# A change to a kernel

A Trainium2 kernel in raw Bass. Each change is traced through the code before it is run; then its result is given, and at the end why.

## The inputs

From the reference program:

~~~python
D_MODEL = 1024
BATCH = 1
SEQ = 128
DEPTH = 2
DEC_BATCH = 1
DEC_SEQ = 512
PAST_LEN = 128
GRID_W = 64
HEAD_DIM = 64
H_NA = 6
H_DN = 4
H_DF = 6
W_NA = H_NA * HEAD_DIM
W_DN = H_DN * HEAD_DIM
W_DF = H_DF * HEAD_DIM
DF_QK = HEAD_DIM // 2
WIN_R = 8
WIN_C = 16
QCB = 16
KCB = 32
CONV_K = 5
CHUNK = 64
Q_BLOCK = 128
D_FF = 2816
N_EXPERTS = 8
TOP_K = 2
MOE_FF = 1408
N_DENSE = (DEPTH + 1) // 2
N_MOE = DEPTH // 2
ALPHA = (2 * DEPTH) ** 0.25
BETA_INIT = (8 * DEPTH) ** -0.25
LN_EPS = 1e-5
RMS_EPS = 1e-6
ROPE_BASE = 10000.0
NEG_INF = -1e30
PROJ_SIZES = (W_NA, W_NA, W_NA, 3 * W_DN, W_DN, 2 * H_DN, 2 * H_DN, W_DF, W_DF, W_DF)
P_IN = 3 * W_NA + 4 * W_DN + 4 * H_DN + 3 * W_DF
kernel_name = 'hybrid_natten_deltanet_diffattn_step'
~~~

The reference program's inputs, by name, type and shape:

~~~text
x_prompt: float32 [1, 128, 1024]
x_sample: float32 [1, 512, 1024]
cache_na_k: float32 [1, 2, 128, 6, 64]
cache_na_v: float32 [1, 2, 128, 6, 64]
cache_df_k: float32 [1, 2, 128, 6, 64]
cache_df_v: float32 [1, 2, 128, 6, 64]
state_dn: float32 [1, 2, 2, 4, 64, 64]
c: float32 [1, 1024]
c_ctx: float32 [1024]
ada_w: float32 [2, 1024, 6144]
ada_b: float32 [2, 6144]
w_in: float32 [2, 1024, 3344]
conv_dn: float32 [2, 5, 768]
a_log_dn: float32 [2, 2, 4]
dt_bias_dn: float32 [2, 2, 4]
onorm_dn: float32 [2, 64]
rpb_na: float32 [2, 6, 15, 31]
lambda_df: float32 [2, 4, 32]
subln_df: float32 [2, 64]
w_out: float32 [2, 1024, 1024]
ln1_g: float32 [2, 1024]
ln1_b: float32 [2, 1024]
ln2_g: float32 [2, 1024]
ln2_b: float32 [2, 1024]
ffn_w_gate: float32 [1, 1024, 2816]
ffn_w_up: float32 [1, 1024, 2816]
ffn_w_down: float32 [1, 2816, 1024]
router_w: float32 [1, 1024, 8]
router_b: float32 [1, 8]
moe_w_gate: float32 [1, 8, 1024, 1408]
moe_w_up: float32 [1, 8, 1024, 1408]
moe_w_down: float32 [1, 8, 1408, 1024]
~~~

## The kernel

This version passes the check below. Parts that the changes do not touch are left out, as marked.

~~~python
import math
from contextlib import ExitStack
import numpy as np
import concourse.bass as bass
from concourse import mybir
ALU = mybir.AluOpType
ACT = mybir.ActivationFunctionType
F32 = mybir.dt.float32
U32 = mybir.dt.uint32
AX = mybir.AxisListType
P = 128
D = 1024
KD = D // P
TILES = 5
TOK = TILES * P
HALF = TOK // 2
DEPTH = 2
HD = 64
H_NA, H_DN, H_DF = 6, 4, 6
W_NA, W_DN, W_DF = H_NA * HD, H_DN * HD, H_DF * HD
DFQ = HD // 2
GRID_W, ROWS = 64, 8
WIN_R, WIN_C = 8, 16
CONV_K = 5
UNIT_FF = 1408
UF = UNIT_FF // P
DENSE_UNITS, EXPERTS = 2, 8
MORE_UNITS = EXPERTS - DENSE_UNITS
ALPHA = (2 * DEPTH) ** 0.25
LN_EPS, RMS_EPS = 1e-5, 1e-6
NEG = -1e30
BANK = 512
ADA_LOADS = 6 * D // P // 2
FEAT_TILES = 18
FEAT_LOADS = FEAT_TILES // 2
TOKM_LOADS = 4
OUT_LOADS = 4
FIRST_FEAT = ADA_LOADS
FIRST_TOKM = FIRST_FEAT + FEAT_LOADS
FIRST_OUT = FIRST_TOKM + TOKM_LOADS
LOADS = FIRST_OUT + OUT_LOADS
RING = 4
RING_W = 2 * KD * P
FIXED_IN_SLOT = [sum((i + 3) % RING == s for i in range(LOADS)) for s in range(RING)]
UNIT_IN_SLOT = [len(range(s, UF, RING)) for s in range(RING)]
C_ID, C_UP, C_LO, C_ONE, C_BLK = (P * i for i in range(5))
C_KEEP = 5 * P
C_LEV = C_KEEP
NLEV = 7
C_ROPE = C_LEV + 2 * NLEV * P
C_BIAS = C_ROPE + P + 2 * 512
SHIFT_W = 63 + P
C_IOTA = C_BIAS + SHIFT_W + GRID_W
C_ALL = C_IOTA + EXPERTS
PR_SUB, PR_ON = 0, HD
PR_ALOG, PR_DTB = 2 * HD, 2 * HD + 8
PR_LAM = PR_DTB + 8
PR_RB = PR_LAM + 4 * DFQ
PR_ADAB = PR_RB + EXPERTS
PR_CONV = PR_ADAB + 6 * KD
PR_SC = PR_CONV + 6 * CONV_K
PR_RW = PR_SC + 4
PR_WAB = PR_RW + KD * EXPERTS
PR_ALL = PR_WAB + KD * 16
VT_W = 1040
NA_J = 14
UNITS_DN = 5
JOBS = TILES * (H_NA + H_DF)
SLOTS = 6
# ... lines 70 to 103 left out
    def __init__(self, eng, sem, per_layer, layer):
        self.eng, self.sem, self.per_layer, self.layer, self.n = eng, sem, per_layer, layer, 0
    def mark(self, ins):
        ins.then_inc(self.sem, 1)
        self.n += 1
        return self.n
    def after(self, n):
        self.eng.wait_ge(self.sem, self.layer * self.per_layer + n)
    def __call__(self, ins):
        self.after(self.mark(ins))
def build(nc, links_per_layer, x_in, cond_in, const_in, par_in, ln_in, ada_in, feat_in, tokm_in, out_in,
# ... lines 115 to 117 left out
    with ExitStack() as ctx:
        arena = ctx.enter_context(nc.sbuf_tensor("arena", [P, 53200], F32))
        psum = ctx.enter_context(nc.psum_tensor("psum", [P, 8 * BANK], F32))
        used = [0]
        def take(n):
            at = used[0]
            used[0] += n
            assert used[0] <= 53200, used[0]
            return arena[:, at:at + n]
        def parts(region, *sizes):
            out, at = [], 0
            for n in sizes:
                out.append(region[:, at:at + n])
                at += n
            assert at <= region.shape[1], (at, region.shape)
            return out
        def bank(b, lo=0, hi=BANK):
            return psum[:, b * BANK + lo:b * BANK + hi]
        def heads(ap, n, w=HD):
            return ap.rearrange("p (h d) -> p h d", h=n)
        keep = take(C_KEEP)
        ident, upper, lower, ones, blocks = (keep[:, i * P:(i + 1) * P] for i in range(5))
        iota8 = take(EXPERTS)
        X = take(TILES * D)
# ... lines 142 to 146 left out
        gate = take(TILES * EXPERTS)
        misc = take(720)
        ring = take(RING * RING_W)
        slot = [ring[:, s * RING_W:(s + 1) * RING_W] for s in range(RING)]
        HTO = take(KD * TOK)
        HT = HTO.rearrange("p (k t) -> p k t", k=KD)
        O = HTO.rearrange("p (t d) -> p t d", t=TILES)
        R1 = take(FEAT_TILES * TOK + TILES * VT_W)
        FT = R1[:, 0:FEAT_TILES * TOK].rearrange("p (i t) -> p i t", i=FEAT_TILES)
        VT = R1[:, FEAT_TILES * TOK:].rearrange("p (t d) -> p t d", t=TILES)
        OT = R1[:, 0:KD * TOK].rearrange("p (k t) -> p k t", k=KD)
        hid_r, acc_r, silu_r = parts(R1, UF * TOK, TILES * D, 2 * TOK)
        HID = hid_r.rearrange("p (f t) -> p f t", f=UF)
        ACC = acc_r.rearrange("p (t d) -> p t d", t=TILES)
        SG = silu_r.rearrange("p (s t) -> p s t", s=2)
        R2 = take(UF * D)
        WD = R2.rearrange("p (f d) -> p f d", f=UF)
        RL = take(4 * D)
# ... lines 165 to 168 left out
        A, AQ, E, AS, XX, XT = (b.rearrange("p (d h j) -> p d h j", d=2, h=4) for b in (bA, bAQ, bE, bS, bX, bXT))
        KV = bKV.rearrange("p (t c) -> p t c", t=TILES)
# ... lines 171 to 180 left out
        (z, zr, za, sp, gg, beta, eg, tl, cd, egb) = parts(misc, *[TILES * 8] * 10)
# ... lines 182 to 185 left out
        unused = misc[:, 712:716]
        def sem(name):
            return ctx.enter_context(nc.semaphore(name))
# ... lines 189 to 194 left out
        s_ring = [sem(f"ring_in{i}") for i in range(RING)]
        s_wd = sem("down_in")
# ... lines 197 to 204 left out
        ring_used = sem("ring_used")
# ... lines 206 to 221 left out
        s_router = sem("router_done")
        s_g = sem("hidden_gate")
        s_u = sem("hidden_up")
        s_down = sem("down_done")
        s_scond = sem("cond_silu")
        a_link = sem("act_link")
        a_ht = sem("act_ht")
# ... lines 229 to 242 left out
        a_gb = sem("act_gate_rows")
        a_sg = sem("act_hidden_silu")
        a_gsil = sem("act_gate_silu")
# ... lines 246 to 249 left out
        v_ht = sem("vec_ht")
# ... lines 251 to 274 left out
        v_hid = sem("vec_hidden")
        v_acc = sem("vec_unit_added")
        v_x2 = sem("vec_x2")
# ... lines 278 to 282 left out
        g_st = sem("pool_state_zero")
        def units_before(l):
            return DENSE_UNITS * l
        def place(l, i):
            return LOADS * l + UF * units_before(l) + i
        def unit_place(l, u, f):
            return LOADS * (l + 1) + UF * (units_before(l) + u) + f
        def fixed_slot(i):
            return (i + 3) % RING
        def fixed_landed(l, i):
            s = fixed_slot(i)
            return s_ring[s], 16 * (FIXED_IN_SLOT[s] * l + UNIT_IN_SLOT[s] * units_before(l) + i // RING + 1)
        def unit_landed(l, u, f):
            s = f % RING
            return s_ring[s], 16 * (FIXED_IN_SLOT[s] * (l + 1) + UNIT_IN_SLOT[s] * (units_before(l) + u) + f // RING + 1)
        CREDIT = 3
        def mixed_before(l, more=0):
            return TILES * l + 1 + more
        def added(U, t=0):
            return TILES * U + t + 1
        def hidden(U, f=0):
            return UF * U + f + 1
        def carry(v):
            v.memset(unused[:, 0:1], 0.0)
# ... lines 307 to 317 left out
        def job_of(it):
            return max(n for n in range(JOBS) if first_item[n] <= it)
        biased_before = [sum(j[1] == "na" and j[0] > 0 for j in jobs[:n]) for n in range(len(jobs) + 1)]
        five_before = [sum(j[0] > 0 for j in jobs[:n]) for n in range(len(jobs) + 1)]
        N_BIASED, N_FIVE = biased_before[-1], five_before[-1]
        PROMPT_JOBS = H_NA + H_DF
        LAST_PROMPT_NA, LAST_PROMPT_DF = H_NA - 1, PROMPT_JOBS - 1
        SEGMENTS = ((0, PROMPT_JOBS), (PROMPT_JOBS, JOBS))
        DN_PE_N = 2 + 2 * (NLEV - 1) + 3
        DN_V = 4 + 2 * (NLEV - 1) + 3
        DN_A = 1 + (NLEV - 2) + 1
        DN_G = 6 + (NLEV - 1)
        block = ctx.enter_context(nc.Block())
        @block.sync
        def _(sp):
# ... lines 333 to 338 left out
            with sp.Fori(0, DEPTH) as l:
                def load(src, i):
                    sp.wait_ge(ring_used, place(l, i) + 1)
                    sp.dma_start(slot[fixed_slot(i)], src).then_inc(s_ring[fixed_slot(i)], 16)
# ... lines 343 to 381 left out
                sp.wait_ge(s_st_out, 128 * (l + 1))
                sp.dma_start(RL[:, 2 * D:4 * D], ln_in[l, 0]).then_inc(s_ln, 16)
                load(out_in[l, OUT_LOADS - 1], LOADS - 1)
                sp.wait_ge(v_x1, TILES * (l + 1))
                sp.dma_start(RL[:, 2 * D:4 * D], ln_in[l, 1]).then_inc(s_ln, 16)
                with sp.Fori(0, DENSE_UNITS + MORE_UNITS * l) as u:
                    for f in range(UF):
                        sp.wait_ge(ring_used, unit_place(l, u, f) + 1)
                        if f == RING:
                            sp.dma_start(R2, down_in[units_before(l) + u]).then_inc(s_wd, 16)
                        sp.dma_start(slot[f % RING], unit_in[units_before(l) + u, f]).then_inc(s_ring[f % RING], 16)
            sp.wait_ge(v_x2, mixed_before(DEPTH))
            sp.dma_start(y_prompt, xt[0]).then_inc(s_y_out, 16)
            for t in range(1, TILES):
# ... lines 396 to 400 left out
        def _(pe):
            pe.wait_ge(s_const, 32)
            pe.wait_ge(s_scond, 1)
            pe.matmul(bank(7, 0, 8), ident, ident[:, 0:8], start=True, stop=True).then_inc(ring_used, CREDIT)
            with pe.Fori(0, DEPTH) as l:
                with pe.Fori(0, ADA_LOADS // RING) as a:
# ... lines 407 to 418 left out
                def turn_input(second):
                    for k in range(KD):
                        if k >= 4:
                            pe.wait_ge(a_ht if k % 2 else v_ht, 16 * l + 8 * second + 2 * (k // 2 - 2) + 2)
                        b = 2 * (k % 4)
                        for t in range(1, TILES):
                            pe.transpose(bank(b, (t - 1) * P, t * P), xt[t][:, k * P:(k + 1) * P], ident)
                        pe.transpose(bank(b + 1, 0, P), xt[0][:, k * P:(k + 1) * P], ident).then_inc(s_tr, 1)
# ... lines 427 to 502 left out
                for n, tiles in enumerate(dn_units):
# ... lines 504 to 549 left out
                    S = states[0 if n == 0 else 1]
# ... lines 551 to 618 left out
                def turn_probs(j):
                    t, kind, h = jobs[j]
                    pr = prob[first_item[j] % SLOTS]
                    pe.wait_ge(v_p, JOBS * l + j + 1)
                    if j >= 1:
                        pe.wait_ge(a_pt, JOBS * l + j)
                    for s in range(1 if t == 0 else TILES):
                        if s == 4:
                            pe.wait_ge(v_o, JOBS * l + j)
                        dst = bank(6, s * P, (s + 1) * P) if s < 4 else bank(7, 0, P)
                        mm = pe.matmul(dst, pr[:, s * P:(s + 1) * P], ident, start=True, stop=True)
                    mm.then_inc(s_pt, 1)
# ... lines 631 to 663 left out
                def gate_rows(second):
                    for c in range(2):
                        for g in range(2):
                            for j in range(4):
                                k = 4 * g + j
                                m = 2 * (KD * (5 if second else 2) + k) + c
                                mm = pe.matmul(bank(4 + 2 * c + g, j * P, (j + 1) * P), mod[:, m:m + 1].broadcast_to([P, P]),
                                               ident, start=True, stop=True)
                            mm.then_inc(s_gb, 1)
                gate_rows(0)
                pe.wait_ge(a_ot, 10 * (l + 1))
                for n in range(20):
# ... lines 676 to 681 left out
                    for k in range(KD):
                        mm = pe.matmul(bank(n % 4, 0, 256), OT[:, k, t * P:(t + 1) * P], w[:, k, :],
                                       start=(k == 0), stop=(k == KD - 1))
                        if k == 0 and t == 0 and c:
                            mm.then_inc(ring_used, 1)
                    mm.then_inc(s_o, 1)
                pe.wait_ge(v_x1, TILES * (l + 1))
                pe.wait_ge(a_gb, 8 * l + 4)
                turn_input(1)
                pe.wait_ge(v_ht, 16 * (l + 1))
                pe.wait_ge(a_ht, 16 * (l + 1))
                for t in range(TILES):
                    for k in range(KD):
# ... lines 695 to 697 left out
                        if k == 0 and t == 0:
                            mm.then_inc(ring_used, 1)
                mm.then_inc(s_router, 1)
                gate_rows(1)
                with pe.Fori(0, DENSE_UNITS + MORE_UNITS * l) as u:
                    U = units_before(l) + u
                    for f in range(UF):
                        b = 4 * (f % 2)
                        pe.wait_ge(*unit_landed(l, u, f))
                        if f == 0:
                            pe.wait_ge(v_rt, l + 1)
                            pe.wait_ge(a_gb, 8 * (l + 1))
                            pe.wait_ge(v_acc, added(U))
                        if f >= 2:
                            pe.wait_ge(v_hid, hidden(U, f - 1))
                        w = slot[f % RING].rearrange("p (i k f) -> p i k f", i=2, k=KD)
                        for i in range(2):
                            for k in range(KD):
                                for g in range(2):
                                    mm = pe.matmul(bank(b + 2 * i + g, 0, HALF), w[:, i, k, :],
                                                   HT[:, k, g * HALF:(g + 1) * HALF], start=(k == 0), stop=(k == KD - 1))
                                    if i == 0 and k == 0 and g == 0 and f:
                                        mm.then_inc(ring_used, 1)
                            mm.then_inc(s_u if i else s_g, 1)
                    pe.wait_ge(s_wd, 16 * (U + 1))
                    for t in range(TILES):
                        b = (4, 6, 0, 2, 4)[t]
                        if t == 0:
                            pe.wait_ge(v_hid, hidden(U, UF))
                        if t == 4:
                            pe.wait_ge(v_acc, added(U, 1))
                        for f in range(UF):
                            for g in range(2):
                                mm = pe.matmul(bank(b + g), HID[:, f, t * P:(t + 1) * P], WD[:, f, g * BANK:(g + 1) * BANK],
                                               start=(f == 0), stop=(f == UF - 1))
                                if t == 0 and f == 0 and g == 0:
                                    mm.then_inc(ring_used, 1)
                        mm.then_inc(s_down, 1)
        @block.scalar
        def _(act):
            act.wait_ge(s_cond, 16)
            act.activation(scond, cond, ACT.Silu).then_inc(s_scond, 1)
            with act.Fori(0, DEPTH) as l:
                link = Links(act, a_link, links_per_layer["act"], l)
                def move_input(second):
                    for k in range(1, KD, 2):
                        act.wait_ge(s_tr, 16 * l + 8 * second + k + 1)
                        at = 2 * (3 * KD * second + k)
                        for c, (lo, hi, src) in enumerate(((0, P, bank(2 * (k % 4) + 1, 0, P)), (P, TOK, bank(2 * (k % 4))))):
                            act.activation(HT[:, k, lo:hi], src, ACT.Identity, bias=mod[:, at + c:at + c + 1],
                                           scale=mod[:, at + 2 * KD + c:at + 2 * KD + c + 1]).then_inc(a_ht, 1)
                act.wait_ge(v_mod, l + 1)
                move_input(0)
# ... lines 751 to 829 left out
                def move_probs(j):
                    w = P if jobs[j][0] == 0 else 4 * P
                    act.wait_ge(s_pt, JOBS * l + j + 1)
                    if j >= 2:
                        act.wait_ge(s_pv, JOBS * l + j - 1)
                    act.copy(probT[j % 2][:, 0:w], bank(6, 0, w)).then_inc(a_pt, 1)
# ... lines 836 to 846 left out
                for n in range(10):
                    t, g = n // 2, n % 2
                    act.wait_ge(s_ot, 10 * l + n + 1)
                    act.copy(OT[:, 4 * g:4 * g + 4, t * P:(t + 1) * P], bank(n % 4).rearrange("p (k j) -> p k j", k=4)).then_inc(a_ot, 1)
                def move_gate_rows(second):
                    for c in range(2):
                        for g in range(2):
                            act.wait_ge(s_gb, 8 * l + 4 * second + 2 * c + g + 1)
                            act.copy(g_row[c][:, g * BANK:(g + 1) * BANK], bank(4 + 2 * c + g)).then_inc(a_gb, 1)
                for d in range(2):
                    act.wait_ge(v_st[d], UNITS_DN * (l + 1))
                move_gate_rows(0)
                def deviations(which):
                    act.wait_ge(v_var, 3 * l + which + 1)
                    link(act.activation(rstd, mv.rearrange("p (t c) -> p t c", t=TILES)[:, :, 1], ACT.Ln, bias=LN_EPS))
                    act.activation(rstd, rstd, ACT.Exp, scale=-0.5).then_inc(a_rstd, 1)
                deviations(1)
                move_input(1)
                move_gate_rows(1)
                act.wait_ge(v_lg, l + 1)
                act.activation(wts[:, 0:5], wts[:, 0:5], ACT.Exp).then_inc(a_rt, 1)
                with act.Fori(0, DENSE_UNITS + MORE_UNITS * l) as u:
                    U = units_before(l) + u
                    for f in range(UF):
                        b = 4 * (f % 2)
                        act.wait_ge(s_g, UF * U + f + 1)
                        act.wait_ge(v_hid, hidden(U, f - 1 if f >= 2 else 0))
                        act.activation(SG[:, f % 2, :].rearrange("p (g t) -> p g t", g=2),
                                       psum[:, b * BANK:(b + 2) * BANK].rearrange("p (g t) -> p g t", g=2)[:, :, 0:HALF],
                                       ACT.Silu).then_inc(a_sg, 1)
                deviations(2)
            found["act"] = link.n
        @block.vector
        def _(v):
            for i, s in enumerate((v_x2, v_acc, v_hid), 1):
                v.memset(unused[:, i:i + 1], 0.0).then_inc(s, 1)
            with v.Fori(0, DEPTH) as l:
                link = Links(v, v_link, links_per_layer["vec"], l)
                v.wait_ge(s_par, 16 * (l + 1))
                v.wait_ge(ring_used, place(l, ADA_LOADS) + CREDIT)
                link(v.tensor_tensor(mod.rearrange("p (f c) -> p f c", c=2), bank(0, 0, 96).rearrange("p (f c) -> p f c", c=2),
                                     par[:, PR_ADAB:PR_ADAB + 48].unsqueeze(2).broadcast_to([P, 48, 2]), ALU.add))
                m2 = mod.rearrange("p (s c f) -> p s c f", s=2, c=3)[:, :, 1, :]
                v.tensor_scalar(m2, m2, 1.0, None, ALU.add).then_inc(v_mod, 1)
                v.wait_ge(v_mod, l + 1)
                def move_input(second):
                    for k in range(0, KD, 2):
                        v.wait_ge(s_tr, 16 * l + 8 * second + k + 1)
                        at = 2 * (3 * KD * second + k)
                        for c, (lo, hi, src) in enumerate(((0, P, bank(2 * (k % 4) + 1, 0, P)), (P, TOK, bank(2 * (k % 4))))):
                            v.tensor_scalar(HT[:, k, lo:hi], src, mod[:, at + 2 * KD + c:at + 2 * KD + c + 1],
                                            mod[:, at + c:at + c + 1], ALU.mult, ALU.add).then_inc(v_ht, 1)
                move_input(0)
                for i in range(0, FEAT_TILES, 2):
# ... lines 901 to 922 left out
                    def tap(k):
                        return par[:, PR_CONV + CONV_K * i + k:PR_CONV + CONV_K * i + k + 1]
# ... lines 925 to 958 left out
                def dirs(ap, d, t):
                    return ap[:, gcol[d][t]:gcol[d][t] + 4]
# ... lines 961 to 966 left out
                for n, tiles in enumerate(dn_units):
                    pb, ab_, gb, vb = (c * (UNITS_DN * l + n) for c in (DN_PE_N, DN_A, DN_G, DN_V))
                    def out4(b, w=P):
                        return bank(b, 0, 4 * w).rearrange("p (h j) -> p h j", h=4)
                    def wide(col, w):
                        return col.unsqueeze(2).broadcast_to([P, 4, w])
# ... lines 973 to 991 left out
                    S = states[0 if n == 0 else 1]
# ... lines 993 to 1087 left out
                def move_last(j):
                    if jobs[j][0] == 0:
                        return
                    v.wait_ge(s_pt, JOBS * l + j + 1)
                    if j >= 2:
                        v.wait_ge(s_pv, JOBS * l + j - 1)
                    v.tensor_copy(probT[j % 2][:, 4 * P:TOK], bank(7, 0, P)).then_inc(v_pt, 1)
                def outputs(j):
                    t, kind, h = jobs[j]
                    at = (0 if kind == "na" else W_NA + W_DN) + h * HD
                    v.wait_ge(s_pv, JOBS * l + j + 1)
                    v.wait_ge(v_p, JOBS * l + j + 1)
                    v.tensor_scalar(O[:, t, at:at + HD], bank(7, 256, 256 + HD), rc[:, j % 4:j % 4 + 1], None, ALU.mult).then_inc(v_o, 1)
# ... lines 1101 to 1136 left out
                def layer_norms(which, done):
# ... lines 1138 to 1146 left out
                    for t in range(TILES):
                        x = xt[t]
                        link(v.tensor_scalar(x, x, mv[:, 2 * t:2 * t + 1], rstd[:, t:t + 1], ALU.subtract, ALU.mult))
                        link(v.tensor_tensor(x, x, ln_g, ALU.mult))
                        v.tensor_tensor(x, x, ln_b, ALU.add).then_inc(done, 1)
                for n in range(20):
                    c, t = n // TILES, n % TILES
                    x = xt[t][:, c * 256:(c + 1) * 256]
                    if n == 0:
                        v.wait_ge(a_gb, 8 * l + 4)
                    v.wait_ge(s_o, 20 * l + n + 1)
                    tmp = tmp_o[:, (n % 2) * 256:(n % 2 + 1) * 256]
# ... lines 1159 to 1164 left out
                move_input(1)
                v.wait_ge(s_router, l + 1)
                link(v.tensor_tensor(lg.rearrange("p (t e) -> p t e", t=TILES), bank(0, 0, 40).rearrange("p (t e) -> p t e", t=TILES),
                                     par[:, PR_RB:PR_RB + EXPERTS].unsqueeze(1).broadcast_to([P, TILES, EXPERTS]), ALU.add))
# ... lines 1169 to 1174 left out
                top3 = top.rearrange("p (t e) -> p t e", t=TILES)
                v.tensor_tensor(wts[:, 0:5].unsqueeze(2), top3[:, :, 1:2], top3[:, :, 0:1], ALU.subtract).then_inc(v_lg, 1)
                link(v.tensor_copy(lg, idx.bitcast(U32)))
                v.wait_ge(a_rt, l + 1)
# ... lines 1179 to 1181 left out
                for t in range(TILES):
# ... lines 1183 to 1186 left out
                    link(v.tensor_tensor(g, g, top[:, e8], ALU.add))
                v.tensor_scalar(gate, gate, par[:, PR_SC + 2:PR_SC + 3], par[:, PR_SC + 3:PR_SC + 4], ALU.mult, ALU.add).then_inc(v_rt, 1)
                with v.Fori(0, DENSE_UNITS + MORE_UNITS * l) as u:
                    U = units_before(l) + u
                    for f in range(UF):
                        b = 4 * (f % 2) + 2
                        v.wait_ge(s_u, UF * U + f + 1)
                        v.wait_ge(a_sg, UF * U + f + 1)
                        v.tensor_tensor(HID[:, f, :].rearrange("p (g t) -> p g t", g=2), SG[:, f % 2, :].rearrange("p (g t) -> p g t", g=2),
                                        psum[:, b * BANK:(b + 2) * BANK].rearrange("p (g t) -> p g t", g=2)[:, :, 0:HALF],
                                        ALU.mult).then_inc(v_hid, 1)
                    v.wait_ge(v_rt, l + 1)
                    v.wait_ge(g_acc, l + 1)
                    v.wait_ge(v_acc, added(U))
                    for t in range(TILES):
                        b = (4, 6, 0, 2, 4)[t]
                        v.wait_ge(s_down, TILES * U + t + 1)
                        v.scalar_tensor_tensor(ACC[:, t, :], psum[:, b * BANK:(b + 2) * BANK], gate[:, bass.ds(u + t * EXPERTS, 1)],
                                               ACC[:, t, :], ALU.mult, ALU.add).then_inc(v_acc, 1)
                v.wait_ge(v_acc, added(units_before(l) + DENSE_UNITS + MORE_UNITS * l))
                v.wait_ge(s_ln, 32 * (l + 1))
                v.wait_ge(a_gb, 8 * (l + 1))
                for t in range(TILES):
                    link(v.tensor_tensor(ACC[:, t, :], ACC[:, t, :], g_row[0 if t == 0 else 1], ALU.mult))
                    link(v.scalar_tensor_tensor(xt[t], xt[t], ALPHA, ACC[:, t, :], ALU.mult, ALU.add))
                layer_norms(2, v_x2)
                v.wait_ge(v_x2, mixed_before(l + 1))
            found["vec"] = link.n
        @block.gpsimd
        def _(pool):
            with pool.Fori(0, DEPTH) as l:
                link = Links(pool, g_link, links_per_layer["pool"], l)
                pool.wait_ge(s_const, 32)
                pool.wait_ge(v_x2, mixed_before(l))
                pool.tensor_tensor(st_p, keep[:, 0:4 * P], keep[:, 0:4 * P], ALU.subtract).then_inc(g_st, 1)
                pool.wait_ge(s_rope, 16 * (l + 1))
                for r in range(6):
                    i = 12 + r
                    pool.wait_ge(a_feat if i % 2 else v_feat, 9 * l + i // 2 + 1)
                    if r >= 2:
                        pool.wait_ge(v_rot, 12 * l + 2 * (r - 1))
                    pool.tensor_tensor(rot[:, (r % 2) * 512:(r % 2 + 1) * 512], FT[:, i, P:TOK], cosT, ALU.mult).then_inc(g_rot, 1)
                pool.wait_ge(a_kv, 5 * (l + 1))
                pool.wait_ge(s_kv_out, 64 * (l + 1))
                pool.wait_ge(v_beta, 2 * (l + 1))
                pool.wait_ge(a_gate, 6 * (l + 1))
                pool.wait_ge(s_lev, 16 * (l + 1))
                id4 = ident.unsqueeze(1).broadcast_to([P, 4, P])
                b3 = beta.rearrange("p (t c) -> p t c", t=TILES)
                for n, tiles in enumerate(dn_units):
                    pb, ab, vb = (c * (UNITS_DN * l + n) for c in (DN_PE_N, DN_A, DN_V))
                    gb = DN_G * (UNITS_DN * l + n)
                    for d in range(2):
                        t = tiles[d]
                        bt = b3[:, t, 4 * d:4 * d + 4]
                        pool.wait_ge(a_dn[d], ab + 1)
                        pool.tensor_tensor(A[:, d], E[:, d], bt.unsqueeze(2).broadcast_to([P, 4, P]), ALU.mult).then_inc(g_dn[d], 1)
                        pool.tensor_tensor(AQ[:, d], E[:, d], (upper, lower)[d].unsqueeze(1).broadcast_to([P, 4, P]), ALU.mult).then_inc(g_dn[d], 1)
                    for d in range(2):
                        t = tiles[d]
                        bt = b3[:, t, 4 * d:4 * d + 4]
                        pool.tensor_tensor(VB[:, d].rearrange("p (h j) -> p h j", h=4), KV[:, t, 256:512].rearrange("p (h j) -> p h j", h=4),
                                           bt.unsqueeze(2).broadcast_to([P, 4, HD]), ALU.mult).then_inc(g_dn[d], 1)
                        pool.tensor_tensor(KTL[:, d].rearrange("p (h j) -> p h j", h=4), KV[:, t, 0:256].rearrange("p (h j) -> p h j", h=4),
                                           tl[:, gcol[d][t]:gcol[d][t] + 4].unsqueeze(2).broadcast_to([P, 4, HD]), ALU.mult).then_inc(g_dn[d], 1)
                    def masked(d, m):
                        return pool.tensor_tensor(AS[:, d], A[:, d], lev[:, d, m].unsqueeze(1).broadcast_to([P, 4, P]), ALU.mult)
                    for d in range(2):
                        pool.wait_ge(v_dn[d], vb + 2)
                        masked(d, 0).then_inc(g_dn[d], 1)
                        pool.wait_ge(g_dn[d], gb + 5)
                        pool.tensor_tensor(XX[:, d], id4, AS[:, d], ALU.subtract).then_inc(g_dn[d], 1)
                    for m in range(1, NLEV):
                        for d in range(2):
                            pool.wait_ge(s_dn[d], pb + (2 if m == 1 else 2 * m - 1))
                            if m == 1:
                                pool.wait_ge(g_dn[d], gb + 6)
                            masked(d, m).then_inc(g_dn[d], 1)
                pool.wait_ge(v_x1, TILES * (l + 1))
                pool.wait_ge(s_o, 20 * (l + 1))
                zero40 = ones.unsqueeze(1).broadcast_to([P, TILES * KD, P])
                pool.tensor_tensor(acc_r.rearrange("p (n j) -> p n j", j=P), zero40, zero40, ALU.subtract).then_inc(g_acc, 1)
            found["pool"] = link.n
    return found
_PROGRAM_INPUTS = ["x", "cond", "const", "par", "ln", "ada", "feat", "tokm", "out", "unit", "down", "ctx_na_k", "ctx_na_v",
                   "ctx_df_k", "ctx_df_v", "state", "rpb"]
_OUTS = [("y_prompt", (P, D)), ("y_sample", (4 * P, D)), ("new_na_k", (DEPTH, P, W_NA)), ("new_na_v", (DEPTH, P, W_NA)),
         ("new_df_k", (DEPTH, P, W_DF)), ("new_df_v", (DEPTH, P, W_DF)), ("new_dn_state", (DEPTH, 2, H_DN, HD, HD))]
def lay_out(x_prompt, x_sample, cache_na_k, cache_na_v, cache_df_k, cache_df_v, state_dn, c, c_ctx, ada_w, ada_b, w_in,
            conv_dn, a_log_dn, dt_bias_dn, onorm_dn, rpb_na, lambda_df, subln_df, w_out, ln1_g, ln1_b, ln2_g, ln2_b,
            ffn_w_gate, ffn_w_up, ffn_w_down, router_w, router_b, moe_w_gate, moe_w_up, moe_w_down):
    L = DEPTH
# ... lines 1279 to 1282 left out
    def rows(v):
        return np.broadcast_to(v[:, None, :], (L, P, v.shape[-1]))
    def tiles_of(w, n):
        w = w.reshape(L, KD, P, n, -1)
        return w.transpose(0, 3, 2, 1, 4).reshape(L, n, P, -1)
# ... lines 1288 to 1303 left out
    def pairs(w):
        t = tiles_of(w, w.shape[-1] // P)
        return t.reshape(L, -1, 2, P, KD * P).transpose(0, 1, 3, 2, 4).reshape(L, -1, P, 2 * KD * P)
# ... lines 1307 to 1310 left out
    def unit_tiles(dense, moe):
        w = np.concatenate([dense[0].reshape(D, DENSE_UNITS, UNIT_FF).transpose(1, 0, 2), moe[0]])
        return w.reshape(-1, KD, P, UF, P).transpose(0, 3, 2, 1, 4).reshape(-1, UF, P, KD * P)
    a["unit"] = np.concatenate([unit_tiles(ffn_w_gate, moe_w_gate), unit_tiles(ffn_w_up, moe_w_up)], -1)
    down = np.concatenate([ffn_w_down[0].reshape(DENSE_UNITS, UNIT_FF, D), moe_w_down[0]])
    a["down"] = down.reshape(-1, UF, P, D).transpose(0, 2, 1, 3).reshape(-1, P, UF * D)
    def feat_major(k):
        return k[0].reshape(L, P, 3, P).transpose(0, 3, 2, 1).reshape(L, P, 3, P)
# ... lines 1319 to 1328 left out
def kernel(**inputs):
# ... lines 1330 to 1332 left out
    def program(links):
        nc = bacc.Bacc("TRN2", target_bir_lowering=False, num_devices=1)
        args = [nc.dram_tensor(f"in_{n}", arrays[n].shape, F32, kind="ExternalInput").ap() for n in _PROGRAM_INPUTS]
        args += [nc.dram_tensor(f"out_{n}", shape, F32, kind="ExternalOutput").ap() for n, shape in _OUTS]
        return nc, build(nc, links, *args)
# ... lines 1338 to 1345 left out
~~~

## The check

Each version is built for the chip and then run in the instruction-level simulator with its race detector on. The run must end, and the outputs must be finite and agree with the reference within bounds. A version can fail by a data race, a semaphore race, a deadlock, NaN or inf, wrong values, a read of memory that it has not written, or a refusal by the build. The simulator fills memory that was never written with NaN and refuses most reads of bytes that still belong to an earlier tile.

## Change 1, to the kernel above

~~~diff
--- before.py
+++ after.py
@@ -7,6 +7,7 @@
 ACT = mybir.ActivationFunctionType
 F32 = mybir.dt.float32
 U32 = mybir.dt.uint32
+F32R = mybir.dt.float32r
 AX = mybir.AxisListType
 P = 128
 D = 1024
@@ -30,6 +31,7 @@
 LN_EPS, RMS_EPS = 1e-5, 1e-6
 NEG = -1e30
 BANK = 512
+KEPT = 11320
 ADA_LOADS = 6 * D // P // 2
 FEAT_TILES = 18
 FEAT_LOADS = FEAT_TILES // 2
@@ -42,7 +44,12 @@
 RING = 4
 RING_W = 2 * KD * P
 FIXED_IN_SLOT = [sum((i + 3) % RING == s for i in range(LOADS)) for s in range(RING)]
-UNIT_IN_SLOT = [len(range(s, UF, RING)) for s in range(RING)]
+DOWN_BLOCKS = [(g, f) for g in range(2) for f in range(UF)]
+DOWN_LOADS = (3, 3, 3, 2, 4, 3, 2, 2)
+HALF_LOADS = len(DOWN_LOADS) // 2
+UNIT_LOADS = UF + len(DOWN_LOADS)
+UNIT_IN_SLOT = [len(range(s, UNIT_LOADS, RING)) for s in range(RING)]
+ADDS = 2 * 5
 C_ID, C_UP, C_LO, C_ONE, C_BLK = (P * i for i in range(5))
 C_KEEP = 5 * P
 C_LEV = C_KEEP
@@ -116,13 +123,19 @@
           y_prompt, y_sample, new_na_k, new_na_v, new_df_k, new_df_v, new_state):
     found = {}
     with ExitStack() as ctx:
-        arena = ctx.enter_context(nc.sbuf_tensor("arena", [P, 53200], F32))
+        arena = ctx.enter_context(nc.sbuf_tensor("arena", [P, KEPT], F32))
+        twins = {}
+        def twin(name, n):
+            with nc.sbuf_tensor(name, [P, n], F32) as plain:
+                pass
+            twins[name] = ctx.enter_context(nc.sbuf_tensor(name + "_rounded", [P, n], F32R))
+            return plain[:, :]
         psum = ctx.enter_context(nc.psum_tensor("psum", [P, 8 * BANK], F32))
         used = [0]
         def take(n):
             at = used[0]
             used[0] += n
-            assert used[0] <= 53200, used[0]
+            assert used[0] <= KEPT, used[0]
             return arena[:, at:at + n]
         def parts(region, *sizes):
             out, at = [], 0
@@ -146,22 +159,31 @@
         mod = take(2 * 6 * KD)
         gate = take(TILES * EXPERTS)
         misc = take(720)
-        ring = take(RING * RING_W)
+        RL = take(4 * D)
+        ring = twin("ring", RING * RING_W)
         slot = [ring[:, s * RING_W:(s + 1) * RING_W] for s in range(RING)]
-        HTO = take(KD * TOK)
+        HTO = twin("input", KD * TOK)
         HT = HTO.rearrange("p (k t) -> p k t", k=KD)
         O = HTO.rearrange("p (t d) -> p t d", t=TILES)
-        R1 = take(FEAT_TILES * TOK + TILES * VT_W)
+        R12 = twin("stage", FEAT_TILES * TOK + TILES * VT_W + 11700)
+        R1 = R12[:, 0:FEAT_TILES * TOK + TILES * VT_W]
         FT = R1[:, 0:FEAT_TILES * TOK].rearrange("p (i t) -> p i t", i=FEAT_TILES)
         VT = R1[:, FEAT_TILES * TOK:].rearrange("p (t d) -> p t d", t=TILES)
         OT = R1[:, 0:KD * TOK].rearrange("p (k t) -> p k t", k=KD)
-        hid_r, acc_r, silu_r = parts(R1, UF * TOK, TILES * D, 2 * TOK)
-        HID = hid_r.rearrange("p (f t) -> p f t", f=UF)
+        R2 = R12[:, FEAT_TILES * TOK + TILES * VT_W:]
+        hid_hi, hid_lo, hi_r, acc_r, hth_r = parts(R12, UF * TOK, UF * TOK, 2 * RING_W, TILES * D, KD * TOK)
+        HID_HI, HID_LO = (r.rearrange("p (f t) -> p f t", f=UF) for r in (hid_hi, hid_lo))
         ACC = acc_r.rearrange("p (t d) -> p t d", t=TILES)
-        SG = silu_r.rearrange("p (s t) -> p s t", s=2)
-        R2 = take(UF * D)
-        WD = R2.rearrange("p (f d) -> p f d", f=UF)
-        RL = take(4 * D)
+        HT_HI = hth_r.rearrange("p (k t) -> p k t", k=KD)
+        def hi_at(p, n):
+            at = RING_W + RING_W // 2 if p == UNIT_LOADS - 1 else p % 2 * RING_W
+            return hi_r[:, at:at + n]
+        def words(p):
+            return RING_W if p < UF else DOWN_LOADS[p - UF] * BANK
+        def high(ap):
+            return r32(ap).bitcast(F32)
+        def r32(ap):
+            return bass.AP(twins[ap.tensor.name], ap.offset, ap.ap)
         g_row = [RL[:, 0:D], RL[:, D:2 * D]]
         ln_g, ln_b = RL[:, 2 * D:3 * D], RL[:, 3 * D:4 * D]
         lev, bA, bAQ, bE, bS, bX, bXT, bKV = parts(R2, 2 * NLEV * P, *[2 * 4 * P] * 6, TILES * 2 * W_DN)
@@ -193,7 +215,6 @@
         s_par = sem("par_in")
         s_ln = sem("ln_in")
         s_ring = [sem(f"ring_in{i}") for i in range(RING)]
-        s_wd = sem("down_in")
         s_lev = sem("level_masks_in")
         s_rope = sem("rope_in")
         s_bias_in = sem("bias_tables_in")
@@ -242,6 +263,9 @@
         a_ot = sem("act_outputs_moved")
         a_gb = sem("act_gate_rows")
         a_sg = sem("act_hidden_silu")
+        a_hh = sem("act_hidden_high")
+        a_hi = sem("act_weights_high")
+        a_hth = sem("act_input_high")
         a_gsil = sem("act_gate_silu")
         a_rt = sem("act_router")
         a_lam = sem("act_lambda")
@@ -274,19 +298,23 @@
         v_lam = sem("vec_lambda_sums")
         v_hid = sem("vec_hidden")
         v_acc = sem("vec_unit_added")
+        v_hl = sem("vec_hidden_low")
+        v_lo = sem("vec_weights_low")
+        v_htl = sem("vec_input_low")
         v_x2 = sem("vec_x2")
         g_link = sem("pool_link")
         g_rot = sem("pool_rot")
         g_dn = [sem(f"pool_dn{d}") for d in range(2)]
         g_init = sem("pool_init")
         g_acc = sem("pool_acc_zero")
+        g_lo = sem("pool_weights_low")
         g_st = sem("pool_state_zero")
         def units_before(l):
             return DENSE_UNITS * l
         def place(l, i):
-            return LOADS * l + UF * units_before(l) + i
+            return LOADS * l + UNIT_LOADS * units_before(l) + i
         def unit_place(l, u, f):
-            return LOADS * (l + 1) + UF * (units_before(l) + u) + f
+            return LOADS * (l + 1) + UNIT_LOADS * (units_before(l) + u) + f
         def fixed_slot(i):
             return (i + 3) % RING
         def fixed_landed(l, i):
@@ -295,11 +323,12 @@
         def unit_landed(l, u, f):
             s = f % RING
             return s_ring[s], 16 * (FIXED_IN_SLOT[s] * (l + 1) + UNIT_IN_SLOT[s] * (units_before(l) + u) + f // RING + 1)
+        ADDED = ADDS // 2
         CREDIT = 3
         def mixed_before(l, more=0):
             return TILES * l + 1 + more
         def added(U, t=0):
-            return TILES * U + t + 1
+            return ADDS * U + t + ADDED
         def hidden(U, f=0):
             return UF * U + f + 1
         def carry(v):
@@ -385,11 +414,14 @@
                 sp.wait_ge(v_x1, TILES * (l + 1))
                 sp.dma_start(RL[:, 2 * D:4 * D], ln_in[l, 1]).then_inc(s_ln, 16)
                 with sp.Fori(0, DENSE_UNITS + MORE_UNITS * l) as u:
-                    for f in range(UF):
-                        sp.wait_ge(ring_used, unit_place(l, u, f) + 1)
-                        if f == RING:
-                            sp.dma_start(R2, down_in[units_before(l) + u]).then_inc(s_wd, 16)
-                        sp.dma_start(slot[f % RING], unit_in[units_before(l) + u, f]).then_inc(s_ring[f % RING], 16)
+                    for p in range(UNIT_LOADS):
+                        sp.wait_ge(ring_used, unit_place(l, u, p) + 1)
+                        if p < UF:
+                            src = unit_in[units_before(l) + u, p]
+                        else:
+                            at = sum(DOWN_LOADS[:p - UF]) * BANK
+                            src = down_in[units_before(l) + u, :, at:at + words(p)]
+                        sp.dma_start(slot[p % RING][:, 0:words(p)], src).then_inc(s_ring[p % RING], 16)
             sp.wait_ge(v_x2, mixed_before(DEPTH))
             sp.dma_start(y_prompt, xt[0]).then_inc(s_y_out, 16)
             for t in range(1, TILES):
@@ -695,44 +727,62 @@
                         mm = pe.matmul(bank(0, t * EXPERTS, (t + 1) * EXPERTS), HT[:, k, t * P:(t + 1) * P],
                                        par[:, PR_RW + EXPERTS * k:PR_RW + EXPERTS * (k + 1)],
                                        start=(k == 0), stop=(k == KD - 1))
-                        if k == 0 and t == 0:
-                            mm.then_inc(ring_used, 1)
                 mm.then_inc(s_router, 1)
                 gate_rows(1)
                 with pe.Fori(0, DENSE_UNITS + MORE_UNITS * l) as u:
                     U = units_before(l) + u
                     for f in range(UF):
-                        b = 4 * (f % 2)
-                        pe.wait_ge(*unit_landed(l, u, f))
+                        b = 0 if f % 2 else 4
                         if f == 0:
+                            pe.wait_ge(g_lo, U + 1)
+                            pe.wait_ge(v_htl, KD * (l + 1))
+                            pe.wait_ge(a_gb, 8 * (l + 1))
+                            pe.wait_ge(v_acc, added(U) - 4)
+                        else:
+                            pe.wait_ge(v_lo, (UNIT_LOADS - 1) * U + f)
+                        if f == 1:
                             pe.wait_ge(v_rt, l + 1)
-                            pe.wait_ge(a_gb, 8 * (l + 1))
                             pe.wait_ge(v_acc, added(U))
                         if f >= 2:
                             pe.wait_ge(v_hid, hidden(U, f - 1))
-                        w = slot[f % RING].rearrange("p (i k f) -> p i k f", i=2, k=KD)
+                        hi, lo = (r32(w).rearrange("p (i k f) -> p i k f", i=2, k=KD) for w in (hi_at(f, RING_W), slot[f % RING]))
                         for i in range(2):
                             for k in range(KD):
-                                for g in range(2):
-                                    mm = pe.matmul(bank(b + 2 * i + g, 0, HALF), w[:, i, k, :],
-                                                   HT[:, k, g * HALF:(g + 1) * HALF], start=(k == 0), stop=(k == KD - 1))
-                                    if i == 0 and k == 0 and g == 0 and f:
+                                for n, (w, x) in enumerate(((hi, HT_HI), (hi, HT), (lo, HT_HI))):
+                                    for g in range(2):
+                                        mm = pe.matmul(bank(b + 2 * i + g, 0, HALF), w[:, i, k, :],
+                                                       r32(x[:, k, g * HALF:(g + 1) * HALF]),
+                                                       start=(k == 0 and n == 0), stop=(k == KD - 1 and n == 2))
+                                        if i == 0 and k == 0 and n == 0 and g == 0:
+                                            mm.then_inc(ring_used, 1)
+                            mm.then_inc(s_u if i else s_g, 1)
+                    for c, n_blocks in enumerate(DOWN_LOADS):
+                        p = UF + c
+                        at = sum(DOWN_LOADS[:c])
+                        pe.wait_ge(v_lo, (UNIT_LOADS - 1) * U + p)
+                        hi, lo = (r32(w).rearrange("p (n d) -> p n d", d=BANK)
+                                  for w in (hi_at(p, words(p)), slot[p % RING][:, 0:words(p)]))
+                        for j in range(n_blocks):
+                            g, f = DOWN_BLOCKS[at + j]
+                            if g == 0:
+                                pe.wait_ge(v_hl, UF * U + f + 1)
+                                if f == 0:
+                                    pe.wait_ge(v_hid, hidden(U, UF - 1))
+                            for n, t in enumerate((0, 1, 2, 3, 4) if g == 0 else (4, 0, 1, 2, 3)):
+                                if f == 0 and g == 0 and t == 4:
+                                    pe.wait_ge(v_hid, hidden(U, UF))
+                                if f == 0 and g == 1 and n:
+                                    pe.wait_ge(v_acc, added(U, n))
+                                b = t if t < 4 else (4, 7)[g]
+                                cols = slice(t * P, (t + 1) * P)
+                                for m, (x, w) in enumerate(((HID_HI, hi), (HID_HI, lo), (HID_LO, hi))):
+                                    mm = pe.matmul(bank(b), r32(x[:, f, cols]), w[:, j, :],
+                                                   start=(f == 0 and m == 0), stop=(f == UF - 1 and m == 2))
+                                    if j == 0 and n == 0 and m == 0:
                                         mm.then_inc(ring_used, 1)
-                            mm.then_inc(s_u if i else s_g, 1)
-                    pe.wait_ge(s_wd, 16 * (U + 1))
-                    for t in range(TILES):
-                        b = (4, 6, 0, 2, 4)[t]
-                        if t == 0:
-                            pe.wait_ge(v_hid, hidden(U, UF))
-                        if t == 4:
-                            pe.wait_ge(v_acc, added(U, 1))
-                        for f in range(UF):
-                            for g in range(2):
-                                mm = pe.matmul(bank(b + g), HID[:, f, t * P:(t + 1) * P], WD[:, f, g * BANK:(g + 1) * BANK],
-                                               start=(f == 0), stop=(f == UF - 1))
-                                if t == 0 and f == 0 and g == 0:
-                                    mm.then_inc(ring_used, 1)
-                        mm.then_inc(s_down, 1)
+                                if f == UF - 1:
+                                    mm.then_inc(s_down, 1)
+                pe.matmul(bank(6, 0, 8), ident, ident[:, 0:8], start=True, stop=True).then_inc(ring_used, 1)
         @block.scalar
         def _(act):
             act.wait_ge(s_cond, 16)
@@ -862,24 +912,43 @@
                     act.activation(rstd, rstd, ACT.Exp, scale=-0.5).then_inc(a_rstd, 1)
                 deviations(1)
                 move_input(1)
+                for k in range(KD):
+                    if k % 2 == 0:
+                        act.wait_ge(v_ht, 16 * l + 8 + k + 2)
+                    else:
+                        act.wait_ge(a_ht, 16 * l + 8 + k + 1)
+                    act.copy(r32(HT_HI[:, k, :]), HT[:, k, :]).then_inc(a_hth, 1)
                 move_gate_rows(1)
                 act.wait_ge(v_lg, l + 1)
                 act.activation(wts[:, 0:5], wts[:, 0:5], ACT.Exp).then_inc(a_rt, 1)
                 with act.Fori(0, DENSE_UNITS + MORE_UNITS * l) as u:
                     U = units_before(l) + u
+                    def weights_high(p):
+                        act.wait_ge(*unit_landed(l, u, p))
+                        act.wait_ge(ring_used, unit_place(l, u, p) - 1 + CREDIT)
+                        act.copy(r32(hi_at(p, words(p))), slot[p % RING][:, 0:words(p)]).then_inc(a_hi, 1)
+                    def hidden_high(f):
+                        act.wait_ge(v_hid, hidden(U, f + 1))
+                        act.copy(r32(HID_HI[:, f, :]), HID_LO[:, f, :]).then_inc(a_hh, 1)
+                    weights_high(0)
                     for f in range(UF):
-                        b = 4 * (f % 2)
+                        b = 0 if f % 2 else 4
+                        weights_high(f + 1)
                         act.wait_ge(s_g, UF * U + f + 1)
-                        act.wait_ge(v_hid, hidden(U, f - 1 if f >= 2 else 0))
-                        act.activation(SG[:, f % 2, :].rearrange("p (g t) -> p g t", g=2),
+                        act.activation(HID_LO[:, f, :].rearrange("p (g t) -> p g t", g=2),
                                        psum[:, b * BANK:(b + 2) * BANK].rearrange("p (g t) -> p g t", g=2)[:, :, 0:HALF],
                                        ACT.Silu).then_inc(a_sg, 1)
+                        if f:
+                            hidden_high(f - 1)
+                    hidden_high(UF - 1)
+                    for p in range(UF + 1, UNIT_LOADS):
+                        weights_high(p)
                 deviations(2)
             found["act"] = link.n
         @block.vector
         def _(v):
-            for i, s in enumerate((v_x2, v_acc, v_hid), 1):
-                v.memset(unused[:, i:i + 1], 0.0).then_inc(s, 1)
+            for i, (s, n) in enumerate(((v_x2, 1), (v_acc, ADDED), (v_hid, 1)), 1):
+                v.memset(unused[:, i:i + 1], 0.0).then_inc(s, n)
             with v.Fori(0, DEPTH) as l:
                 link = Links(v, v_link, links_per_layer["vec"], l)
                 v.wait_ge(s_par, 16 * (l + 1))
@@ -1164,6 +1233,10 @@
                 v.wait_ge(v_x1, TILES * (l + 1))
                 move_input(1)
                 v.wait_ge(s_router, l + 1)
+                for k in range(KD):
+                    v.wait_ge(a_hth, 8 * l + k + 1)
+                    v.tensor_tensor(r32(HT[:, k, :]), HT[:, k, :], high(HT_HI[:, k, :]), ALU.subtract).then_inc(v_htl, 1)
+                v.wait_ge(s_router, l + 1)
                 link(v.tensor_tensor(lg.rearrange("p (t e) -> p t e", t=TILES), bank(0, 0, 40).rearrange("p (t e) -> p t e", t=TILES),
                                      par[:, PR_RB:PR_RB + EXPERTS].unsqueeze(1).broadcast_to([P, TILES, EXPERTS]), ALU.add))
                 for t in range(TILES):
@@ -1188,21 +1261,41 @@
                 v.tensor_scalar(gate, gate, par[:, PR_SC + 2:PR_SC + 3], par[:, PR_SC + 3:PR_SC + 4], ALU.mult, ALU.add).then_inc(v_rt, 1)
                 with v.Fori(0, DENSE_UNITS + MORE_UNITS * l) as u:
                     U = units_before(l) + u
+                    def weights_low(p):
+                        v.wait_ge(a_hi, UNIT_LOADS * U + p + 1)
+                        w = slot[p % RING][:, 0:words(p)]
+                        v.tensor_tensor(r32(w), w, high(hi_at(p, words(p))), ALU.subtract).then_inc(v_lo, 1)
+                    def hidden_low(f):
+                        v.wait_ge(a_hh, UF * U + f + 1)
+                        h = HID_LO[:, f, :]
+                        v.tensor_tensor(r32(h), h, high(HID_HI[:, f, :]), ALU.subtract).then_inc(v_hl, 1)
+                    def add(g):
+                        for n, t in enumerate((0, 1, 2, 3, 4) if g == 0 else (4, 0, 1, 2, 3)):
+                            b = t if t < 4 else (4, 7)[g]
+                            acc = ACC[:, t, g * BANK:(g + 1) * BANK]
+                            v.wait_ge(s_down, ADDS * U + TILES * g + n + 1)
+                            v.scalar_tensor_tensor(acc, bank(b), gate[:, bass.ds(u + t * EXPERTS, 1)], acc,
+                                                   ALU.mult, ALU.add).then_inc(v_acc, 1)
                     for f in range(UF):
-                        b = 4 * (f % 2) + 2
+                        b = (0 if f % 2 else 4) + 2
+                        weights_low(f + 1)
                         v.wait_ge(s_u, UF * U + f + 1)
                         v.wait_ge(a_sg, UF * U + f + 1)
-                        v.tensor_tensor(HID[:, f, :].rearrange("p (g t) -> p g t", g=2), SG[:, f % 2, :].rearrange("p (g t) -> p g t", g=2),
-                                        psum[:, b * BANK:(b + 2) * BANK].rearrange("p (g t) -> p g t", g=2)[:, :, 0:HALF],
+                        h = HID_LO[:, f, :].rearrange("p (g t) -> p g t", g=2)
+                        v.tensor_tensor(h, h, psum[:, b * BANK:(b + 2) * BANK].rearrange("p (g t) -> p g t", g=2)[:, :, 0:HALF],
                                         ALU.mult).then_inc(v_hid, 1)
+                        if f:
+                            hidden_low(f - 1)
+                    hidden_low(UF - 1)
                     v.wait_ge(v_rt, l + 1)
                     v.wait_ge(g_acc, l + 1)
                     v.wait_ge(v_acc, added(U))
-                    for t in range(TILES):
-                        b = (4, 6, 0, 2, 4)[t]
-                        v.wait_ge(s_down, TILES * U + t + 1)
-                        v.scalar_tensor_tensor(ACC[:, t, :], psum[:, b * BANK:(b + 2) * BANK], gate[:, bass.ds(u + t * EXPERTS, 1)],
-                                               ACC[:, t, :], ALU.mult, ALU.add).then_inc(v_acc, 1)
+                    for p in range(UF + 1, UF + HALF_LOADS + 1):
+                        weights_low(p)
+                    add(0)
+                    for p in range(UF + HALF_LOADS + 1, UNIT_LOADS):
+                        weights_low(p)
+                    add(1)
                 v.wait_ge(v_acc, added(units_before(l) + DENSE_UNITS + MORE_UNITS * l))
                 v.wait_ge(s_ln, 32 * (l + 1))
                 v.wait_ge(a_gb, 8 * (l + 1))
@@ -1266,6 +1359,10 @@
                 pool.wait_ge(s_o, 20 * (l + 1))
                 zero40 = ones.unsqueeze(1).broadcast_to([P, TILES * KD, P])
                 pool.tensor_tensor(acc_r.rearrange("p (n j) -> p n j", j=P), zero40, zero40, ALU.subtract).then_inc(g_acc, 1)
+                with pool.Fori(0, DENSE_UNITS + MORE_UNITS * l) as u:
+                    U = units_before(l) + u
+                    pool.wait_ge(a_hi, UNIT_LOADS * U + 1)
+                    pool.tensor_tensor(r32(slot[0]), slot[0], high(hi_at(0, RING_W)), ALU.subtract).then_inc(g_lo, 1)
             found["pool"] = link.n
     return found
 _PROGRAM_INPUTS = ["x", "cond", "const", "par", "ln", "ada", "feat", "tokm", "out", "unit", "down", "ctx_na_k", "ctx_na_v",
@@ -1313,7 +1410,7 @@
         return w.reshape(-1, KD, P, UF, P).transpose(0, 3, 2, 1, 4).reshape(-1, UF, P, KD * P)
     a["unit"] = np.concatenate([unit_tiles(ffn_w_gate, moe_w_gate), unit_tiles(ffn_w_up, moe_w_up)], -1)
     down = np.concatenate([ffn_w_down[0].reshape(DENSE_UNITS, UNIT_FF, D), moe_w_down[0]])
-    a["down"] = down.reshape(-1, UF, P, D).transpose(0, 2, 1, 3).reshape(-1, P, UF * D)
+    a["down"] = down.reshape(-1, UF, P, 2, BANK).transpose(0, 2, 3, 1, 4).reshape(-1, P, UF * D)
     def feat_major(k):
         return k[0].reshape(L, P, 3, P).transpose(0, 3, 2, 1).reshape(L, P, 3, P)
     a["ctx_na_k"], a["ctx_df_k"] = feat_major(cache_na_k), feat_major(cache_df_k)
~~~

### Trace

1. Hunks in order.
 - Constants: `F32R`, `KEPT = 11320`, `DOWN_LOADS`, `UNIT_LOADS = 11 + 8 = 19`, `ADDS = 10`.
 - Memory: `twin` opens an F32 tensor, closes it, then opens an F32R tensor of the same size. Ring, HTO and R1+R2 become twins. `R12` is split into `hid_hi, hid_lo, hi_r, acc_r, hth_r`.
 - Semaphores: `s_wd` goes; `a_hh, a_hi, a_hth, v_hl, v_lo, v_htl, g_lo` arrive. `added` is rescaled.
 - sync: 19 loads per unit through the ring.
 - PE: the router increment goes; three products per matmul; a down phase over blocks; a trailing dummy matmul into bank 6.
 - Scalar: `HT_HI`, `weights_high`, `hidden_high`. Vector: low parts and `add(g)`. Pool: low part of load 0. Host: `down` layout.

2. Space. R1 = 18·640 + 5·1040 = 16720 words; R12 = 28420. Ring = 4·2048 = 8192; HTO = 5120. With KEPT the total is 11320 + 8192 + 5120 + 28420 = 53052 words, 212208 bytes, against the old 53200 words, 212800 bytes. The limit is about 208 KiB. It fits. Split of R12: 7040 + 7040 + 4096 + 5120 + 5120 = 28416 ≤ 28420. R2 has 11700 words instead of 11264, so its attention-stage parts still fit. The arena lost 8192 + 5120 + 16720 + 11264 = 41296 words; 53200 − 41296 = 11904, and KEPT is 11320. Does the arena still fit? keep 640, iota 8, X 5120, mod 96, gate 40, misc 720 and RL 4096 make 10720, leaving 600 for partly left-out takes. Their sizes are not shown; the `take` assert uses the new bound, and the old total is not printed.

3. Overlap by lifetime. `acc_r` starts at 18176, past R1 (16720), so it lies in R2 (offset 1456). Before, ACC lay in R1. Pool zeroes ACC after `v_x1` and `s_o` reach layer completion. R2 holds lev, the delta-rule buffers and, in left-out lines, perhaps the attention buffers. All outputs are consumed before `s_o` through `a_ot`, so those readers finish first. `hth_r` runs 23296–28416, also in R2. Scalar writes it after `v_ht` of `move_input(1)`, which follows `v_x1`. `tmp_o` is left out; its reader on vector precedes `v_x1`. Next-layer writes into R2 by sync are in left-out lines; previously down loads of R2 were also separated from them.

4. Ring credits. Per layer place grows by LOADS + 19·units. Old PE increments were the router's one plus 10 from f ≥ 1 plus one at down. New: 11 from unit loads and 8 from down, 19 per unit, plus one dummy after the loop. The router's increment moved to the first f=0 matmul and the layer's last credit to the dummy. Sum per layer: fixed part previously had one router increment; now one dummy. Equal. During unit p, the first matmul of p raises the counter to place(p)+CREDIT: previously the router increment gave `unit_place(0)+CREDIT`, now the matmul of p=0 does so after its start. Sync needs place(p)+1 for load p, so load p+3 needs place(p)+4 = (place(p)+3)+1, which arrives one matmul later than before? Initial 3 credits: place 0,1,2 load immediately. An increment at first use of load i gives value i+CREDIT+(0 or 1).

5. Pinning that offset. In the fixed phase, vector waits `place(l, ADA_LOADS)+CREDIT`, reached after ADA_LOADS loads. The old unit increment at f=1 marks load f=0 finished; so finishing loads 0..i−1 gives i+3. The first matmul of p completes after all p−1 matmuls, so its value should be place(p)+3. The old router increment marked the last fixed load finished: place(unit 0)+3. New p=0 first matmul takes that role. Load p+2 needs place(p)+3, so it is allowed once p begins, into slot (p+2)%4, last used by p−2. Safe, and no deadlock: p=0 and p=1 need counts ≤ place(0)+2, present beforehand. p=2 needs p=0's start. The next layer's first load is after the dummy: count LOADS·(l+1)+…+3. Consistent.

6. Scalar's `weights_high(p)` waits `unit_place(p) − 1 + CREDIT`: the first matmul of p−1 done, so load p−2, the former user of that `hi_at` half, is finished. For p=0, count place(0)+2 precedes PE's dependency: reached by the last unit's p=18 first matmul, value place(18)+3 = place(next 0)+2. That means p=17 finished, but p=18 may still be read. `hi_at(18)` is the upper half of half 1, offset 3072, 1024 words (2·512): 3072–4096. p=0 uses 0–2048; no overlap. p=1 waits place(1)+2, the p=0 first matmul, so 18 is finished. p=17 is odd, 2·512 words at 2048–3072; p=18 at 3072 does not overlap it, and p=16 (3·512 at 0) is done. Does DOWN_LOADS sum to 22? 3+3+3+2+4+3+2+2 = 22, halves 11 and 11. p=15 has 2048 words. Good.

7. Slot reuse across units: 19 % 4 = 3, yet slot is p%4. p=18 uses slot 2, p=17 slot 1, p=16 slot 0. Next p=0 slot 0 needs place(0)+1 = place(18)+2: p=17's first matmul, value place(17)+3. p=16 is finished then. Next p=1 needs place(18)+3: p=17 done, slot 1 free. p=2 slot 2 needs p=0's first matmul: p=18 done. Fine. p=3 slot 3, former p=15, fine. Layer entry: LOADS fixed slot of last is (LOADS−1+3)%4; LOADS = 24+9+4+4 = 41, giving 3. Load 0 of units is slot 0 with former fixed load 38 (slot 1)… i=37 is slot 0, finished well before. Layer exit: load 0 is slot 3, past p=15; load 1 slot 0; p=16. i=2 goes to slot 1 (p=17), allowed at place(2)+1 = dummy or earlier. Place(0) next +1..+3 all by the dummy. Load 0 may start at p=17's start: slot 3 free. Good.

8. Low writers. Slot p is overwritten by vector only after `a_hi` p. But pool does load 0 while vector does 1..18: `v_lo` count 18·U + p; matches. Is `v_lo` in order? One engine, yes. PE p=0 waits `g_lo`. Sync overwriting after PE use. `a_hi` for pool 19U+1, count right.

9. Is the PE in deadlock? PE f=1 waits `v_acc added(U)`, 10U+5. Vector's initial memset adds 5; after U−1's add(1), 10U+5. At f=0 it waits 10U+1: the first add of group 1's last pass, t=4 from bank 7, plus add(0) all. f=0 uses banks 4–7; bank 4 was read by add(0), bank 7 by the first of add(1). Right. f=1 uses 0–3, needing all adds. Vector order: `weights_low(f+1)` precedes the HID multiply; scalar's `weights_high(f+1)` needs first matmul of f, which has started. Closed. Down p=12: scalar follows `hidden_high(10)`, needs `v_hid`. p=11 is made at f=10. Fine. p=16 low lies after `add(0)`, which needs group 0 of p=11..14; blocks there are 11, done. `weights_high(16)` waits p=15's first matmul, whose low is... HALF_LOADS=4, so vector does p=12..15 before add(0), and p=15 is group 1's first. PE at p=15 begins t=4 into bank 7, no wait; then t=0 waits `added(U,1)`, 10U+6, first of add(0). Closed.

10. Down banks. Group 0 uses 0,1,2,3,4. f=10 is even, banks 4–7; f=9 uses 0–3. `v_hid` for UF−1 covers f=9 multiply, banks 2,3; silu of f=9 precedes it via `a_sg`. t=4 waits hidden(U,UF). Group 1 t=4 in bank 7, after f=10 read. Waits n=1..4 give added n for t=n−1: t=0 gets +1. Right. The dummy in bank 6 is beside no reader: f=10's multiply was waited.

11. Silu: HID_LO slice f is written while the previous unit may still read it. Scalar's `s_g` for f=0 comes after PE's prior unit in order. `hidden_high` waits `v_hid`; HID_HI is safe likewise. Vector subtracts after `a_hh`. First-unit HID space overlays OT, read until `s_o`; `s_g` follows. `mod` and `gate` untouched.

12. HT. The router reads HT in fp32; vector waits `s_router`, then subtracts in place, with `v_htl` 8 per layer. Scalar read HT earlier, guarded by `a_hth`. PE f=0 waits `v_htl`; HT_HI is implied. Scalar's read of HT behind `a_ht` waits for its own completions. For even k it waits 16l+8+k+2: pairs k=0 need 2, correct; odd k=1 needs 2, correct.

13. F32R operands. Is a tensor written through one name and read through another rounded? PE operands all pass `r32`, written via `r32` by ACT, DVE and Pool. Moving N=320 and 512, banks within 512. Memory aliases by address; the left-out stages use the plain names. `high` bitcasts back. `bass.AP(twins[...], ap.offset, ap.ap)` depends on `plain` and its twin sharing address; the freed region is taken by the same size. Is ap.offset for R12 slices in elements? Same width. The trailing dummy is fp32 as before.

14. Values. hi·hi + hi·lo + lo·hi drops lo·lo only. Down host layout (unit, p, g, f, d) matches `DOWN_BLOCKS`, g-major. `ACC` adds g half columns at g·512. Correct.

15. Weighing. Next-layer reuse of FT over HID_HI: PE's down reads finish before `s_down`, and `v_x2` orders layers. FT writers in layer l+1 follow PE's matmuls. R2 loads next layer (`s_lev`) depend on left-out waits; ACC in R2 offset 1456 is within lev's 1792 words, and ACC is read by vector after the loop until `v_x2`. HT_HI and the end of `hi_r` also fall in R2. The old down load left R2 free once PE finished; now lev needs the vector's ACC reads done. That wait is in left-out lines and unchanged; formerly a lev wait on `v_x2` or an ada-stage count is undecidable. Since the diff leaves it unchanged, the riskiest access is this one; the printed lines show no fault. Pool's own zeroing of `st_p` waits `v_x2, mixed_before(l)`, a comparable guard. The forecast is a pass, with that residue.

Verdict before the run: it passes the check (chance of passing: 70 in 100).

### Result

The version passed the check.

## Why change 1 passed

A near version read memory that it had not written, or went out of bounds:

~~~text
RuntimeError: Attempt to read data for sbuf tensor stage (id: 11) accessed memory that's potentially conflicting with
  - stage_rounded (line 131, 
~~~

From that version to this one:

~~~diff
--- before.py
+++ after.py
@@ -181,4 +181,6 @@
         def words(p):
             return RING_W if p < UF else DOWN_LOADS[p - UF] * BANK
+        def high(ap):
+            return r32(ap).bitcast(F32)
         def r32(ap):
             return bass.AP(twins[ap.tensor.name], ap.offset, ap.ap)
@@ -1234,5 +1236,5 @@
                 for k in range(KD):
                     v.wait_ge(a_hth, 8 * l + k + 1)
-                    v.tensor_tensor(r32(HT[:, k, :]), HT[:, k, :], HT_HI[:, k, :], ALU.subtract).then_inc(v_htl, 1)
+                    v.tensor_tensor(r32(HT[:, k, :]), HT[:, k, :], high(HT_HI[:, k, :]), ALU.subtract).then_inc(v_htl, 1)
                 v.wait_ge(s_router, l + 1)
                 link(v.tensor_tensor(lg.rearrange("p (t e) -> p t e", t=TILES), bank(0, 0, 40).rearrange("p (t e) -> p t e", t=TILES),
@@ -1263,9 +1265,9 @@
                         v.wait_ge(a_hi, UNIT_LOADS * U + p + 1)
                         w = slot[p % RING][:, 0:words(p)]
-                        v.tensor_tensor(r32(w), w, hi_at(p, words(p)), ALU.subtract).then_inc(v_lo, 1)
+                        v.tensor_tensor(r32(w), w, high(hi_at(p, words(p))), ALU.subtract).then_inc(v_lo, 1)
                     def hidden_low(f):
                         v.wait_ge(a_hh, UF * U + f + 1)
                         h = HID_LO[:, f, :]
-                        v.tensor_tensor(r32(h), h, HID_HI[:, f, :], ALU.subtract).then_inc(v_hl, 1)
+                        v.tensor_tensor(r32(h), h, high(HID_HI[:, f, :]), ALU.subtract).then_inc(v_hl, 1)
                     def add(g):
                         for n, t in enumerate((0, 1, 2, 3, 4) if g == 0 else (4, 0, 1, 2, 3)):
@@ -1361,5 +1363,5 @@
                     U = units_before(l) + u
                     pool.wait_ge(a_hi, UNIT_LOADS * U + 1)
-                    pool.tensor_tensor(r32(slot[0]), slot[0], hi_at(0, RING_W), ALU.subtract).then_inc(g_lo, 1)
+                    pool.tensor_tensor(r32(slot[0]), slot[0], high(hi_at(0, RING_W)), ALU.subtract).then_inc(g_lo, 1)
             found["pool"] = link.n
     return found
~~~

The place that could most easily break is the read of the high half. Scalar writes it through the rounded name: `act.copy(r32(HT_HI[:, k, :]), HT[:, k, :])`. The subtraction must then read those bytes under that same name. `high` does this: `r32(ap).bitcast(F32)` keeps the `stage_rounded` tensor and only changes the dtype.

The near version passed plain `HT_HI[:, k, :]`, `hi_at(...)` and `HID_HI[:, f, :]` instead. Those are views of `stage`, and the simulator refused a read of `stage` as conflicting with `stage_rounded`. The rule comes from the message and the check's text: the simulator refuses most reads of bytes under a tensor other than the one that last wrote them, even where two tensors share the address.

The printed message does not name the instruction. It is likely vector's `HT_HI` subtraction, since scalar's `weights_high(0)` waits on `v_lg`, which vector raises later.

The remaining plain reads keep the rule. `slot` was just loaded by a plain DMA, `HT` was written plain by `move_input`, and `HID_LO` was written plain by the Silu and the multiply. PE reads all the split operands through `r32`. What the near version would do on a chip is not run; its plain reads name the same addresses behind the same waits.

The trace in hindsight. Step 13 held the deciding place but closed it weakly: "Memory aliases by address" does not satisfy the checker, which tracks the tensor name. `high bitcasts back` was noted, not why it is needed.

False steps. Step 5: "The next layer's first load is after the dummy"; it needs place+1, reached at p=17's first matmul. Step 7: "dummy or earlier"; load 2 needs place+3, and only place+2 exists before the dummy. Step 14's "drops lo·lo only" is unproved rather than false: the low halves are written through `r32` too, and nothing printed says whether they lose bits there.

Steps 2, 3 and 15 rested on left-out takes and waits. The pass settles the 600 spare words and the reuse of R2 in the simulator.

To carry over. When a change gives one SBUF region two tensor names of different dtype, check for every read that it uses the name of the last writer, bitcasting that name where another dtype is wanted.
